# A change to a kernel

A Trainium2 kernel in raw Bass. Each change is traced through the code before it is run; then its result is given, and at the end why.

## The inputs

From the reference program:

~~~python
D_MODEL = 1024
BATCH = 1
SEQ = 128
DEPTH = 2
DEC_BATCH = 1
DEC_SEQ = 512
PAST_LEN = 128
GRID_W = 64
D_MIX = D_MODEL
SSD_WIDTH = D_MIX // 2
SSD_HEAD_DIM = 64
SSD_HEADS = SSD_WIDTH // SSD_HEAD_DIM
SSD_GROUPS = 2
SSD_STATE = 64
SSD_CONV = 5
SSD_CHUNK = 128
SSD_XBC = SSD_WIDTH + 2 * SSD_GROUPS * SSD_STATE
MLA_WIDTH = D_MIX - SSD_WIDTH
MLA_V_DIM = 64
MLA_HEADS = MLA_WIDTH // MLA_V_DIM
MLA_NOPE_DIM = 64
MLA_ROPE_DIM = 32
MLA_Q_RANK = 384
MLA_KV_RANK = 256
ROPE_THETA = 10000.0
Q_BLOCK = 128
D_FF = 2816
N_EXPERTS = 8
TOP_K = 2
D_FF_EXPERT = 1408
N_DENSE_LAYERS = (DEPTH + 1) // 2
N_MOE_LAYERS = DEPTH // 2
N_MOD = 6
EPS = 1e-6
IN_COLS = SSD_WIDTH + SSD_XBC + 2 * SSD_HEADS + MLA_Q_RANK + MLA_KV_RANK + MLA_ROPE_DIM
kernel_name = "hybrid_ssd_mla_prefix_diffusion_step"
~~~

The reference program's inputs, by name, type and shape:

~~~text
x_prompt: float32 [1, 128, 1024]
x_sample: float32 [1, 512, 1024]
cache_ckv: float32 [1, 2, 128, 256]
cache_krope: float32 [1, 2, 128, 32]
state_ssm: float32 [1, 2, 2, 8, 64, 64]
c: float32 [1, 1024]
c_ctx: float32 [1024]
w_mod: float32 [2, 1024, 6144]
b_mod: float32 [2, 6144]
norm_pre_mix: float32 [2, 1024]
norm_post_mix: float32 [2, 1024]
norm_pre_ffn: float32 [2, 1024]
norm_post_ffn: float32 [2, 1024]
w_in: float32 [2, 1024, 1968]
conv_w: float32 [2, 5, 768]
conv_b: float32 [2, 768]
dt_bias: float32 [2, 2, 8]
a_log: float32 [2, 2, 8]
d_skip: float32 [2, 8]
ssd_norm: float32 [2, 512]
q_norm: float32 [2, 384]
w_uq: float32 [2, 384, 768]
kv_norm: float32 [2, 256]
w_ukv: float32 [2, 256, 1024]
mla_norm: float32 [2, 512]
w_out: float32 [2, 1024, 1024]
ffn_w_gate: float32 [1, 1024, 2816]
ffn_w_up: float32 [1, 1024, 2816]
ffn_w_down: float32 [1, 2816, 1024]
moe_router: float32 [1, 1024, 8]
moe_w_gate: float32 [1, 8, 1024, 1408]
moe_w_up: float32 [1, 8, 1024, 1408]
moe_w_down: float32 [1, 8, 1408, 1024]
~~~

## The kernel

This version passes the check below. Parts that the changes do not touch are left out, as marked.

~~~python
# ... lines 1 to 3 stand in the diff
F32 = mybir.dt.float32
F32R = mybir.dt.float32r
U32 = mybir.dt.uint32
ALU = mybir.AluOpType
ACT = mybir.ActivationFunctionType
AX_X = mybir.AxisListType.X
P = 128
D = 1024
KD = D // P
LAT = 512
CTX = 128
T = LAT + CTX
# ... lines 16 to 19 left out
SSDW, NH, HD, NG, NS = 512, 8, 64, 2, 64
XBC = SSDW + 2 * NG * NS
XF = XBC // P
TAPS = 5
PADW = 2 + LAT + 2 + 2 + CTX + 2
QR, KVR, ROPE, NOPE, VD = 384, 256, 32, 64, 64
# ... lines 26 to 32 left out
C_KR = C_KV + KVR
IN_COLS = C_KR + ROPE
NMOD = 6
FE = 1408
FT = FE // P
NE = 8
# ... lines 39 to 44 stand in the diff
        self.base = 0
        self.sent = 0
    def up(self, n=1):
        self.sent += n
        return self.sem, n
    def at(self, n):
        return self.sem, self.base + n
    def close(self):
        self.base, self.sent = self.base + self.sent, 0
# ... lines 54 to 57 left out
class Program:
    def __init__(self, nc, io, ctx):
        self.nc, self.io, self.ctx = nc, io, ctx
# ... lines 61 to 64 left out
        sb = self.sb
        self.psum = ctx.enter_context(nc.psum_tensor("psum", [P, 8, 512], F32))
        self.x = sb("x", [P, TB, D])
        self.ident = sb("ident", [P, P])
        self.ones = sb("ones", [P, P])
# ... lines 70 to 79 stand in the diff
        self.rstd = sb("rstd", [P, TB])
    def sb(self, name, shape, dt=F32, ctx=None):
        return (ctx or self.ctx).enter_context(self.nc.sbuf_tensor(name, shape, dt))
    def sig(self, name):
        if name not in self.signals:
            self.signals[name] = self.free.pop() if self.free else Signal(self.nc, self.ctx, name)
        return self.signals[name]
    def close_stage(self):
        for s in self.signals.values():
            s.close()
# ... lines 90 to 92 left out
def chained(signal):
    count = [0]
    def link(eng, ins):
        count[0] += 1
# ... lines 97 to 133 stand in the diff
QK = KD // QUARTERS
MM_STEPS = 2
UNIT_STEPS = MM_STEPS + 1
class Modulation:
    def __init__(self, p, units, bank, own, tag, ring):
        self.p, self.units, self.bank, self.ring = p, units, bank, ring
# ... lines 140 to 143 left out
        self.landed = [p.sig(f"weights_landed{r}") for r in range(ring)]
# ... lines 145 to 147 left out
        self.quarters = range(QUARTERS * len(units))
    def load(self, sp):
        for i in self.quarters:
            (l, u), q = self.units[i // QUARTERS], i % QUARTERS
# ... lines 152 to 159 stand in the diff
            pe.wait_ge(*self.row_out.at(n + 1))
            for j in range(UNIT // P):
                last = pe.transpose(p.psum[:, self.bank, j * P:(j + 1) * P], self.row[:, j * P:(j + 1) * P], p.ident[:])
# ... lines 163 to 166 left out
        for q in range(2):
            i = QUARTERS * n + 2 * kind + q
            pe.wait_ge(*self.landed[i % self.ring].at(16 * (i // self.ring + 1)))
# ... lines 170 to 177 left out
    def on_vector(self, dve, step):
        p, (kind, n) = self.p, self.steps[step]
        l, u = self.units[n]
        if kind == MM_STEPS - 1:
            dve.wait_ge(*self.used.at(MM_STEPS * (n + 1)))
            dve.tensor_copy(self.row[:], p.psum[:, self.bank, :]).then_inc(*self.row_out.up())
        elif kind == "t":
            dve.wait_ge(*self.turned.at(n + 1))
            per = UNIT // P
            groups = p.psum[:, self.bank].rearrange("p (m g c) -> p m c g", m=per, g=QUARTERS)[:, :, 0:2, :]
            dve.tensor_reduce(self.sums[:], groups, AX_X, ALU.add).then_inc(*self.summed.up())
# ... lines 189 to 192 left out
    def vectors(self, dve, link, l, which, kinds):
        p = self.p
        if self.units:
            dve.wait_ge(*self.taken.at(len(self.units)))
        if "scale" in kinds:
            scale = p.mod[:, l, (3 * which + 1) * KD:(3 * which + 2) * KD, :]
            link(dve, dve.scalar_tensor_tensor(
                out=p.scale_in[:, l, which], in0=scale, scalar=1.0,
                in1=p.gains[:, l, 2 * which].to_broadcast([P, KD, 2]), op0=ALU.add, op1=ALU.mult))
        if "gate" in kinds:
            gate = p.mod[:, l, (3 * which + 2) * KD:(3 * which + 3) * KD, :]
            link(dve, dve.tensor_tensor(p.gate_out[:, l, which], gate,
# ... lines 205 to 219 stand in the diff
        p.silu_wide = p.sb("silu_wide_first", [P, KD, 32], ctx=own)
        junk = p.sb("fm_junk", [P, D], ctx=own)
# ... lines 222 to 257 stand in the diff
    dg, tr, ev, far_ev, hi_done, lo_done = (p.sig(n) for n in (
        "pn_diagonal", "pn_turned", "pn_evicted", "pn_far_out", "weights_hi", "weights_lo"))
    with ExitStack() as own:
        diagonal = p.sb(f"pn_diagonal{l}{which}", [P, 2, P], ctx=own)
        hf = p.sb(f"pn_h{l}{which}", [P, 2, KD, P], ctx=own) if split else None
        with nc.Block() as block:
            if weights:
                @block.sync
                def _(sp):
                    for i in range(2):
                        weights.load(sp, i)
# ... lines 269 to 275 left out
            def _(act):
                for b in range(TB):
# ... lines 278 to 281 left out
                    for k in range(KD // 2, KD):
                        last = act.activation(home(b, k), turned(b, k), ACT.Identity, scale=p.scale_in[:, l, which, k, s:s + 1],
                                              bias=p.mod[:, l, 3 * which * KD + k, s:s + 1])
# ... lines 285 to 292 left out
            def _(pe):
                for b in range(TB):
                    pe.wait_ge(*dg.at(b + 1))
                    if b >= 4:
                        pe.wait_ge(*ev.at(b - 3))
                        pe.wait_ge(*far_ev.at(b - 3))
                    for k in range(KD):
                        last = pe.matmul(turned(b, k), p.x[:, b, k * P:(k + 1) * P], diagonal[:, b % 2],
                                         start=True, stop=True)
                    last.then_inc(*tr.up())
            if clear is not None:
                @block.gpsimd
                def _(pool):
                    pool.memset(clear, 0.0)
            @block.vector
            def _(dve):
                def spread(b):
                    if b >= 2:
                        dve.wait_ge(*tr.at(b - 1))
                    dve.tensor_scalar(diagonal[:, b % 2], p.ident[:], p.rstd[:, b:b + 1], None, ALU.mult).then_inc(*dg.up())
# ... lines 313 to 336 left out
def squares_of(p, act, b, junk, ready, squared):
    act.wait_ge(*ready)
    act.activation(junk, p.x[:, b], ACT.Square, accum_out=p.stat[:, b:b + 1]).then_inc(*squared.up())
    act.wait_ge(*squared.at(b + 1))
def deviations(p, dve, squared, mean, root):
    dve.wait_ge(*squared.at(TB))
    dve.tensor_scalar(p.stat[:], p.stat[:], 1.0 / D, EPS, ALU.mult, ALU.add).then_inc(*mean.up())
    dve.wait_ge(*root.at(1))
    dve.reciprocal(p.rstd[:], p.rstd[:])
def root_of_means(p, act, mean, root):
    act.wait_ge(*mean.at(1))
    act.activation(p.rstd[:], p.stat[:], ACT.Sqrt).then_inc(*root.up())
class InWeights:
# ... lines 350 to 355 stand in the diff
        self.hi = p.sb(f"win_hi{l}", [P, 2, KD * self.WIDEST], F32R, ctx=ctx)
        self.lo = p.sb(f"win_lo{l}", [P, 2, KD * self.WIDEST], F32R, ctx=ctx)
        own = p.stream_signals
        self.landed, (self.hi_done, self.lo_done) = own[0:2], own[2:4]
    def view(self, tile, i):
        lo, hi = self.PIECES[i]
        return tile[:, i % 2, 0:KD * (hi - lo)]
    def by_block(self, tile, i):
        return self.view(tile, i).rearrange("p (k c) -> p k c", k=KD)
    def load(self, sp, i):
# ... lines 366 to 373 stand in the diff
    def split_lo(self, pool, i):
        pool.wait_ge(*self.hi_done.at(i + 1))
        pool.tensor_tensor(self.view(self.lo, i), self.view(self.raw, i), self.view(self.hi, i).bitcast(F32),
                           ALU.subtract).then_inc(*self.lo_done.up())
# ... lines 378 to 384 stand in the diff
    feature_pieces = XF // 2
    pieces = range(len(w.PIECES))
    groups = [(i, 2 * i + f, half) for i in range(feature_pieces) for f in range(2) for half in range(2)] + \
# ... lines 388 to 404 stand in the diff
                    row = io[name][l].rearrange("a b -> (a b)") if name != "d_skip" else io[name][l]
                    sp.dma_start(t[name][:], row.partition_broadcast(P)).then_inc(*small_ahead.up(16))
# ... lines 407 to 412 left out
            def _(pool):
                pool.memset(pad[:, :, 0:2], 0.0)
                pool.memset(pad[:, :, 2 + LAT:6 + LAT], 0.0)
                pool.memset(pad[:, :, PADW - 2:PADW], 0.0).then_inc(*pads.up())
                for i in pieces[1:]:
                    w.split_lo(pool, i)
            @block.scalar
            def _(act):
                def silu(f):
                    act.wait_ge(*conv_done.at(f + 1))
# ... lines 423 to 429 stand in the diff
                    w.split_hi(act, i)
                    for f in range(max(2 * i - 3, 0), min(2 * i - 1, XF)):
                        silu(f)
                for g, (i, b, _) in enumerate(groups):
                    if g >= by_vector:
                        lo, hi = w.PIECES[i]
                        act.wait_ge(*mm.at(g + 1))
                        act.activation(t["z"][:, b, lo:hi], p.psum[:, g % 8, 0:hi - lo], ACT.Silu).then_inc(*z_out.up())
# ... lines 438 to 454 left out
                    last.then_inc(*mm.up())
            @block.vector
# ... lines 457 to 463 stand in the diff
                        lo, hi = w.PIECES[i]
                        for c0, c1, tile in homes:
# ... lines 466 to 478 left out
                    if j >= 2:
                        dve.wait_ge(*silu_done.at(j - 1))
# ... lines 481 to 487 left out
                    ins.then_inc(*conv_done.up())
# ... lines 489 to 492 left out
def stage_ssd(p, l, t):
    nc, io = p.nc, p.io
    small, st_in = p.sig("ssd_small_ahead"), p.sig("ssd_state_ahead")
    dve_c = p.sig("dve_chain")
# ... lines 497 to 508 left out
    with ExitStack() as own:
        def sb(name, shape):
            return p.sb(f"ssd_{name}{l}", shape, ctx=own)
# ... lines 512 to 515 left out
        da, el, bias = sb("da", by_way), sb("el", by_way), sb("bias", by_way)
# ... lines 517 to 540 left out
        def by_block(tile):
            return tile.rearrange("p d b h -> p b d h")
        with nc.Block() as block:
            @block.sync
            def _(sp):
                mod.load(sp)
                sp.wait_ge(*fin_out.at(1))
                for d in range(2):
                    for g in range(2):
                        sp.dma_start(io["new_ssm"][0, l, d, 4 * g:4 * g + 4].rearrange("(j h) q n -> (h q) j n", h=2),
                                     stl[:, d, :, g * NS:(g + 1) * NS]).then_inc(*fin_stored.up(16))
                sp.wait_ge(*fin_stored.at(64))
            @block.scalar
            def _(act):
                act.wait_ge(*small.at(0))
# ... lines 556 to 602 left out
            def _(pe):
# ... lines 604 to 608 left out
                for i, b in enumerate(turn_order):
# ... lines 610 to 613 left out
                    pe.transpose(p.psum[:, 5 + b // 4, (b % 4) * P:(b % 4 + 1) * P], xbc[:, 4, b * P:(b + 1) * P],
                                 p.ident[:]).then_inc(*turned.up())
# ... lines 616 to 695 left out
            def _(dve):
                link = chained(dve_c)
                dve.wait_ge(*small.at(0))
# ... lines 699 to 728 left out
                dve.tensor_tensor(by_block(bias[:]), natural(lnd), by_block(la), ALU.subtract).then_inc(*bias_ready.up())
# ... lines 730 to 746 left out
                def advance(n):
                    first = cdg[:, 0, n, :]
                    both = bass.AP(tensor=first.tensor, offset=first.offset,
# ... lines 750 to 801 left out
def stage_attention(p, l, t, slots=None):
    nc, io = p.nc, p.io
    w_in, gains_in, cache_in = p.sig("at_w_in"), p.sig("at_gains_in"), p.sig("at_cache_in")
    mean, root, rs = p.sig("at_mean"), p.sig("at_root"), p.sig("at_rstd")
# ... lines 806 to 812 left out
    dve_c = p.sig("dve_chain")
    QF, VF = QR // P, KVR // P
    with ExitStack() as own:
        def sb(name, shape):
# ... lines 817 to 823 stand in the diff
        stat, rstd = t["stat"], sb("rstd", [P, 2, TB])
        cqT = sb("cqT", [P, QF, T])
# ... lines 826 to 842 left out
        def keys_of(b):
            return (0, PAST + LAT) if b < LB else (PAST + LAT, KEYS)
# ... lines 845 to 852 stand in the diff
                sp.dma_start(past[:], io["cache_ckv"][0, l]).then_inc(*cache_in.up(16))
                sp.wait_ge(*zeroed.at(1))
                sp.dma_start(krt[:, 0, NOPE:QD], io["cache_krope"][0, l]).then_inc(*cache_in.up(16))
                sp.dma_start(wq[:], io["w_uq"][l].rearrange("(k p) f -> p k f", p=P)).then_inc(*w_in.up(16))
                sp.dma_start(wkv[:], io["w_ukv"][l].rearrange("(k p) f -> p k f", p=P)).then_inc(*w_in.up(16))
# ... lines 858 to 860 left out
                mod.load(sp)
                if slots:
                    sp.wait_ge(*zeroed.at(2))
                    for i in range(1, MAX_BLOCKS + 2):
                        sp.dma_start(slots["slots"][i * SL:(i + 1) * SL], zeros[:]).then_inc(slots["cleared"], 16)
                sp.wait_ge(*new_out.at(32))
            @block.gpsimd
            def _(pool):
                pool.memset(krt[:], 0.0).then_inc(*zeroed.up())
                if slots:
                    pool.memset(zeros[:], 0.0).then_inc(*zeroed.up())
            @block.scalar
            def _(act):
                act.wait_ge(*mean.at(1))
                act.activation(rstd[:], stat[:], ACT.Sqrt).then_inc(*root.up())
                for n, (b, h) in enumerate(items):
# ... lines 877 to 883 left out
                    act.activation(prob[:, n % 2, 0:hi - lo].rearrange("p (a k) -> p a k", a=2),
                                   p.psum[:, 2 * (n % 2):2 * (n % 2) + 2, 0:w], ACT.Exp,
                                   bias=mx[:, n % (2 * NH), 1:2], scale=SCALE,
                                   accum_out=total[:, b % 2, h:h + 1]).then_inc(*e_ready.up())
            @block.tensor
            def _(pe):
# ... lines 890 to 911 left out
                pe.wait_ge(*w_in.at(32))
# ... lines 913 to 994 left out
            def _(dve):
                link = chained(dve_c)
                def rotate(u, b, n):
                    def quarters(ap):
# ... lines 999 to 1009 left out
                dve.tensor_scalar(stat[:, 0], stat[:, 0], 1.0 / QR, EPS, ALU.mult, ALU.add)
                dve.tensor_scalar(stat[:, 1], stat[:, 1], 1.0 / KVR, EPS, ALU.mult, ALU.add).then_inc(*mean.up())
# ... lines 1012 to 1018 stand in the diff
                    dve.tensor_scalar(cq[:, b], cq[:, b], rstd[:, 0, b:b + 1], None, ALU.mult).then_inc(*kvn.up())
                dve.wait_ge(*zeroed.at(1))
# ... lines 1021 to 1107 left out
def gate_rows(p, pe, l, which, gr_ps, gr_ev, first_bank=0):
    for s in range(2):
        for k in range(KD):
            last = pe.matmul(p.psum[:, first_bank + 2 * s + k // 4, (k % 4) * P:(k % 4 + 1) * P],
                             p.gate_out[:, l, which, k, s:s + 1].to_broadcast([P, P]), p.ident[:], start=True, stop=True)
# ... lines 1113 to 1119 stand in the diff
    gr_ps, gr_ev, mm, sq2, m2, r2, res = (p.sig(n) for n in (
        "gate_ps", "gate_out", "out_ps", "out_squares", "out_mean", "out_root", "residual"))
    squared, x_mean, x_root = p.sig("x_squared"), p.sig("x_mean"), p.sig("x_root")
    dve_c = p.sig("dve_chain")
    with ExitStack() as own:
        def sb(name, shape):
            return p.sb(f"op_{name}{l}", shape, ctx=own)
# ... lines 1127 to 1133 stand in the diff
        yf = sb("yf", [P, 2, KD, P])
        y_hi, y_lo = (p.sb(f"op_y_{n}{l}", [P, 2, KD, P], F32R, ctx=own) for n in ("hi", "lo"))
        rows = sb("rows", [P, 2, D])
        upd = t["qkv_room"][:, 2 * KD * quarter:2 * KD * quarter + 2 * D].rearrange("p (r c) -> p r c", r=2)
        parts = (t["y_ssd"], t["o"])
# ... lines 1139 to 1152 stand in the diff
                pool.tensor_copy(w_hi[:, 0], raw[:, 0]).then_inc(*hi_done.up())
                for i in range(4):
                    pool.wait_ge(*hi_done.at(i + 1))
                    pool.tensor_tensor(w_lo[:, i], raw[:, i % 2], w_hi[:, i].bitcast(F32),
                                       ALU.subtract).then_inc(*lo_done.up())
            @block.scalar
            def _(act):
# ... lines 1160 to 1165 left out
                act.wait_ge(*mean.at(1))
                act.activation(rstd[:], stat[:], ACT.Sqrt).then_inc(*root.up())
                for b in range(TB):
# ... lines 1169 to 1172 left out
                    if 1 <= b < 4:
                        act.wait_ge(*landed[b % 2].at(16 * (b // 2 + 1)))
                        act.wait_ge(*hi_done.at(b))
                        act.activation(w_hi[:, b], raw[:, b % 2], ACT.Copy).then_inc(*hi_done.up())
# ... lines 1177 to 1217 left out
            def _(dve):
                link = chained(dve_c)
                dve.wait_ge(*gr_ps.at(1))
                dve.tensor_copy(rows[:].rearrange("p s (a c) -> p (s a) c", a=2), p.psum[:, 0:4]).then_inc(*gr_ev.up())
                dve.wait_ge(*sq.at(2 * TB))
# ... lines 1223 to 1229 stand in the diff
                        last = dve.tensor_scalar(yf[:, b % 2, k],
                                                 p.psum[:, 2 * (b % 2) + k // 4, (k % 4) * P:(k % 4 + 1) * P],
                                                 gain[:, k:k + 1], None, ALU.mult)
# ... lines 1233 to 1247 left out
def take_residual(p, dve, link, b, src, rows, upd, stat2, rstd2, sq2, m2, r2, res):
# ... lines 1249 to 1251 left out
    dve.tensor_scalar(stat2[:, b, 0:1], stat2[:, b, 0:1], 1.0 / D, EPS, ALU.mult, ALU.add).then_inc(*m2.up())
# ... lines 1253 to 1259 left out
SL = P
MAX_BLOCKS = (2 * T - NE) // SL + NE
SLOT_ROWS = (MAX_BLOCKS + 2) * SL
def stage_router(p, l, hT, r):
    nc, io = p.nc, p.io
    r_in, lg_ps, best, e2_done, turned_act, turned_dve, iota_done, pos_ps, ht_ps = (
        p.sig(n) for n in ("router_in", "router_ps", "router_best", "router_exp", "router_ht_act", "router_ht_dve",
                           "router_iota", "router_pos", "router_ht_ps"))
    mask_ready, strict_ready, slots_ready = p.sig("router_mask"), p.sig("router_strict"), p.sig("router_slots")
    x_kept = p.sig("router_x_kept")
    dve_c = p.sig("dve_chain")
    ht = r["ht"]
    with ExitStack() as own:
        def sb(name, shape, dt=F32):
            return p.sb(f"rt_{name}{l}", shape, dt, ctx=own)
# ... lines 1275 to 1286 left out
        before = sb("before", [P, MAX_BLOCKS, NE])
        eb, fresh = sb("eb", [P, MAX_BLOCKS]), sb("fresh", [P, MAX_BLOCKS])
        with nc.Block() as block:
            @block.sync
            def _(sp):
                sp.dma_start(wr[:], io["moe_router"][0].rearrange("(k p) e -> p k e", p=P)).then_inc(*r_in.up(16))
                sp.dma_start(r["kept_x"].rearrange("(b p) d -> p b d", p=P), p.x[:]).then_inc(*x_kept.up(16))
                sp.wait_ge(*r_in.at(16))
                sp.wait_ge(*x_kept.at(16))
            @block.gpsimd
            def _(pool):
# ... lines 1298 to 1300 left out
                pool.tensor_tensor(strict[:], p.tri[:, 0], p.ident[:], ALU.subtract).then_inc(*strict_ready.up())
# ... lines 1302 to 1304 left out
                pool.wait_ge(r["cleared"], 16 * (MAX_BLOCKS + 1))
# ... lines 1306 to 1334 left out
            def _(act):
                for b in range(TB):
                    act.wait_ge(*ht_ps.at(b + 1))
                    act.activation(ht[:, b, 0:512], p.psum[:, 4 + 2 * (b % 2)], ACT.Copy).then_inc(*turned_act.up())
                act.wait_ge(*best.at(1))
                act.activation(e2[:], diff[:], ACT.Exp).then_inc(*e2_done.up())
            @block.vector
            def _(dve):
# ... lines 1343 to 1355 left out
                for b in range(TB):
                    dve.wait_ge(*ht_ps.at(b + 1))
                    dve.tensor_copy(ht[:, b, 512:D], p.psum[:, 5 + 2 * (b % 2)]).then_inc(*turned_dve.up())
# ... lines 1359 to 1388 left out
G_PIECES = 2 * FT
PIECES = G_PIECES + KD
# ... lines 1391 to 1410 left out
def stage_sparse_experts(p, l, r):
    nc, io = p.nc, p.io
# ... lines 1413 to 1419 left out
    x_in, x_turned, he_hi_done, he_lo_done = sem("ex_x_in"), sem("ex_x_turned"), sem("ex_he_hi"), sem("ex_he_lo")
    y_out, y_stored = sem("ex_y_out"), sem("ex_y_stored")
    credit = {lo_done: SPLIT, piece_done: N, hid: 2, whole_done: WG, ht_done: 1, x_turned: 1}
    with ExitStack() as own:
        def sb(name, shape, dt=F32):
            return p.sb(f"ex_{name}{l}", shape, dt, ctx=own)
        own_raw = N - TB
        raw = sb("raw", [P, own_raw, D])
# ... lines 1428 to 1445 left out
        with nc.Block() as block:
            @block.sync
            def _(sp):
# ... lines 1449 to 1451 left out
                with sp.Fori(0, MAX_BLOCKS) as b:
                    with sp.If(b < n):
# ... lines 1454 to 1456 left out
                        sp.dma_start(xg[:], slot_rows((b + 1) * SL)).then_inc(*x_in.up(16))
# ... lines 1458 to 1464 left out
                sp.dma_start(xg[:], slot_rows((n + 1) * SL)).then_inc(*x_in.up(16))
            @block.scalar
            def _(act):
# ... lines 1468 to 1475 left out
                act.dma_start(r["slots"][0:SL], ysb[:]).then_inc(*y_stored.up(16))
# ... lines 1477 to 1522 left out
            def _(pe):
# ... lines 1524 to 1532 left out
                with pe.Fori(0, MAX_BLOCKS) as b:
                    with pe.If(b < n):
# ... lines 1535 to 1546 left out
                        for i, (g, q) in enumerate(GROUP_PIECES):
# ... lines 1548 to 1552 left out
                            for j in range(deep):
                                k = q * deep + j
                                cols = slice(j * width, (j + 1) * width)
# ... lines 1556 to 1562 left out
                        for f in range(FT):
# ... lines 1564 to 1571 left out
                            for half in range(2):
                                cols = slice(half * 512, (half + 1) * 512)
# ... lines 1574 to 1628 left out
def stage_combine(p, l, r):
    nc, io = p.nc, p.io
# ... lines 1631 to 1634 left out
    dve_c = p.sig("dve_chain")
    with ExitStack() as own:
        def sb(name, shape):
            return p.sb(f"co_{name}{l}", shape, ctx=own)
        got = sb("got", [P, TB, 2, D])
        junk, rows, upd = sb("junk", [P, 512]), sb("rows", [P, 2, D]), sb("upd", [P, 2, D])
# ... lines 1641 to 1645 left out
            def _(pool):
                pool.wait_ge(r["y_last"], 16)
                for b in range(TB):
                    for j in range(2):
                        pool.indirect_dma_start(
                            out=got[:, b, j], out_offset=None, in_=r["slots"],
                            in_offset=bass.IndirectOffsetOnAxis(ap=r["slot"][:, j, b:b + 1], axis=0)
                            ).then_inc(*fetched[b].up(16))
            @block.sync
            def _(sp):
                sp.dma_start(p.x[:], r["kept_x"].rearrange("(b p) d -> p b d", p=P)).then_inc(*x_back.up(16))
                for b in range(TB):
                    sp.wait_ge(*res.at(b + 1))
                    out = io["y_sample"][0, b * P:(b + 1) * P] if b < LB else io["y_prompt"][0]
                    sp.dma_start(out, p.x[:, b]).then_inc(*stored.up(16))
                sp.wait_ge(*stored.at(16 * TB))
            @block.scalar
            def _(act):
                for b in range(TB):
                    act.wait_ge(*mixed.at(b + 1))
                    for half in range(2):
                        act.activation(junk[:], mix(b)[:, half], ACT.Square,
                                       accum_out=stat2[:, b, half:half + 1]).then_inc(*sq2.up())
                        act.wait_ge(*sq2.at(2 * b + half + 1))
                    act.wait_ge(*m2.at(b + 1))
                    act.activation(rstd2[:, b:b + 1], stat2[:, b, 0:1], ACT.Sqrt).then_inc(*r2.up())
            @block.tensor
            def _(pe):
                gate_rows(p, pe, l, 1, gr_ps, gr_ev)
# ... lines 1675 to 1691 left out
def stage_dense(p, l, hi, lo, acc):
    nc, io = p.nc, p.io
    halves_ff = 2
    sem = lambda name: p.ctx.enter_context(nc.semaphore(f"{name}{l}"))
# ... lines 1696 to 1699 left out
    with ExitStack() as own:
        def sb(name, shape, dt=F32):
            return p.sb(f"ex_{name}{l}", shape, dt, ctx=own)
        raw = sb("raw", [P, 2, FE])
# ... lines 1704 to 1714 left out
        with nc.Block() as block:
            @block.sync
            def _(sp):
                with sp.Fori(0, halves_ff) as e:
                    for i in range(PIECES):
                        sp.wait_ge(lo_done, (e + 1) * PIECES + i - 1)
                        sp.dma_start(raw[:, i % 2, 0:size(i)].rearrange("p (k c) -> p k c", c=P),
                                     source(e, i)).then_inc(raw_in[i % 2], 16)
            @block.scalar
            def _(act):
                with act.Fori(0, halves_ff) as e:
                    for i in range(PIECES):
                        act.wait_ge(raw_in[i % 2], e * (8 * PIECES) + 16 * (i // 2 + 1))
                        act.wait_ge(piece_done, (e + 1) * PIECES + last_user(SLOT, i) + 1)
                        act.activation(wh[:, SLOT[i], 0:size(i)], raw[:, i % 2, 0:size(i)], ACT.Copy).then_inc(hi_done, 1)
                        f = (i - 3) // 2
                        if i % 2 == 1 and 0 <= f < FT:
                            act.wait_ge(piece_done, (e + 1) * PIECES + 2 * f + 1)
                            act.wait_ge(taken, (e + 1) * PIECES + 2 * f)
                            act.activation(sg[:].rearrange("p (a c) -> p a c", a=2),
                                           p.psum[:, 2 * PAIR[2 * f]:2 * PAIR[2 * f] + 2, 0:HT],
                                           ACT.Silu).then_inc(gate_act, 1)
            @block.gpsimd
            def _(pool):
                with pool.Fori(0, halves_ff) as e:
                    for i in range(PIECES):
                        pool.wait_ge(hi_done, e * PIECES + i + 1)
                        ins = pool.tensor_tensor(wl[:, SLOT[i], 0:size(i)], raw[:, i % 2, 0:size(i)],
                                                 wh[:, SLOT[i], 0:size(i)].bitcast(F32), ALU.subtract)
                        ins.then_inc(lo_done, 1)
            @block.tensor
            def _(pe):
                pe.wait_ge(zeroed, 1)
                with pe.Fori(0, halves_ff) as e:
                    for i in range(PIECES):
                        pe.wait_ge(lo_done, (e + 1) * PIECES + i + 1)
                        pe.wait_ge(taken, (e + 1) * PIECES + last_user(PAIR, i) + 1)
# ... lines 1752 to 1755 left out
                        for k in range(steps):
                            cols = slice(k * P, (k + 1) * P)
# ... lines 1758 to 1764 left out
            def _(dve):
                dve.memset(sg[:, 0:1], 0.0).then_inc(lo_done, PIECES)
                dve.memset(sg[:, 1:2], 0.0).then_inc(piece_done, PIECES)
                dve.memset(sg[:, 2:3], 0.0).then_inc(taken, PIECES)
                dve.engine_nop().then_inc(zeroed, 1)
                with dve.Fori(0, halves_ff) as e:
                    links = 0
                    def link(ins):
                        nonlocal links
                        links += 1
                        ins.then_inc(chain, 1)
                        dve.wait_ge(chain, e * n_link + links)
                    for i in range(PIECES):
                        if i < G_PIECES and i % 2 == 0:
                            continue
                        dve.wait_ge(piece_done, (e + 1) * PIECES + i + 1)
# ... lines 1781 to 1795 left out
def stage_ffn_out(p, l, acc, token_major):
    nc, io = p.nc, p.io
    gr_ps, gr_ev, mm, sq2, m2, r2, res = (p.sig(n) for n in (
        "gate_ps", "gate_out", "out_ps", "out_squares", "out_mean", "out_root", "residual"))
    squared, x_mean, x_root = p.sig("x_squared"), p.sig("x_mean"), p.sig("x_root")
    dve_c = p.sig("dve_chain")
    with ExitStack() as own:
        def sb(name, shape):
            return p.sb(f"fo_{name}{l}", shape, ctx=own)
        junk, rows, upd = sb("junk", [P, D]), sb("rows", [P, 2, D]), sb("upd", [P, 2, D])
# ... lines 1806 to 1827 left out
            def _(pe):
                gate_rows(p, pe, l, 1, gr_ps, gr_ev)
                for b in range(0 if token_major else TB):
                    if b >= 2:
                        pe.wait_ge(*res.at(b - 1))
                    for k in range(KD):
                        last = pe.transpose(p.psum[:, 4 + 2 * (b % 2) + k // 4, (k % 4) * P:(k % 4 + 1) * P],
                                            acc[:, k, b * P:(b + 1) * P], p.ident[:])
                    last.then_inc(*mm.up())
            @block.vector
            def _(dve):
                link = chained(dve_c)
                dve.wait_ge(*gr_ps.at(1))
                link(dve, dve.tensor_copy(rows[:].rearrange("p s (a c) -> p (s a) c", a=2), p.psum[:, 0:4]))
                for b in range(TB):
                    take_residual(p, dve, link, b, source(b), rows, upd,
                                  stat2, rstd2, sq2, m2, r2, res)
                deviations(p, dve, squared, x_mean, x_root)
    p.close_stage()
def build(nc, io):
    with ExitStack() as ctx:
        p = Program(nc, io, ctx)
        slot_dram = nc.dram_tensor("slots", (SLOT_ROWS, D), F32, kind="Internal").ap()
        slots = {"slots": slot_dram}
        for name in ("cleared", "dispatched", "y_last"):
# ... lines 1853 to 1859 stand in the diff
                def sb(name, shape, where=mixer):
                    return p.sb(f"mx_{name}{l}", shape, ctx=where)
                t = {"z": sb("z", [P, TB, SSDW]), "dtcq": sb("dtcq", [P, TB, 2 * NH + QR]),
                     "ckr": sb("ckr", [P, TB, KVR + ROPE]),
# ... lines 1864 to 1906 left out
def rope_tables():
    import numpy as np
    rows = LAT // 64
    row = np.repeat(np.arange(rows, dtype=np.float32), 64)
# ... lines 1911 to 1917 left out
def expert_pieces(gate, up):
    import numpy as np
    g, u = gate.reshape(NE, KD, P, FE), up.reshape(NE, KD, P, FE)
    out = []
    for lo, hi, deep in GROUPS:
        both = np.concatenate([g[..., lo:hi], u[..., lo:hi]], axis=-1)
# ... lines 1924 to 1929 stand in the diff
    import numpy as np
    import concourse.bacc as _bacc
    from concourse.bass_utils import run_bass_kernel_spmd as _run
# ... lines 1933 to 1938 stand in the diff
        io[name] = nc.dram_tensor(name, a.shape, mybir.dt.from_np(a.dtype), kind="ExternalInput").ap()
    for name, shape in _OUTS.items():
        io[name] = nc.dram_tensor(f"out_{name}", shape, F32, kind="ExternalOutput").ap()
# ... lines 1942 to 1944 left out
~~~

## The check

Each version is built for the chip and then run in the instruction-level simulator with its race detector on. The run must end, and the outputs must be finite and agree with the reference within bounds. A version can fail by a data race, a semaphore race, a deadlock, NaN or inf, wrong values, a read of memory that it has not written, or a refusal by the build. The simulator fills memory that was never written with NaN and refuses most reads of bytes that still belong to an earlier tile.

## Change 1, to the kernel above

~~~diff
--- before.py
+++ after.py
@@ -1,3 +1,4 @@
+import itertools
 from contextlib import ExitStack
 import concourse.bass as bass
 from concourse import mybir
@@ -39,6 +40,10 @@
 EPS = 1e-6
 SCALE = float(QD) ** -0.5
 FAR = -1e30
+VECTORS = (("b_mod", NMOD * KD), ("gains", 4 * KD), ("conv_taps", XF * TAPS), ("conv_bias", XF), ("q_norm", QR // P),
+           ("group_norms", KD))
+LAYER_COLS = sum(n for _, n in VECTORS)
+VECTOR_COLS = 2 * KD + 2 * LAYER_COLS
 class Signal:
     def __init__(self, nc, ctx, name):
         self.sem = ctx.enter_context(nc.semaphore(name))
@@ -70,10 +75,18 @@
         self.tri = sb("tri", [P, 2, P])
         self.far = sb("far", [P, 2, P])
         self.far_r, self.ident_r = sb("far_r", [P, 2, P], F32R), sb("ident_r", [P, P], F32R)
-        self.silu_c = sb("silu_c", [P, KD, 2])
+        self.vectors = sb("vectors_sb", [P, VECTOR_COLS])
+        self.silu_c = self.vectors[:, 0:2 * KD].rearrange("p (k s) -> p k s", k=KD)
         self.mod = sb("mod", [P, 2, NMOD * KD, 2])
-        self.b_mod = sb("b_mod_t", [P, 2, NMOD * KD])
-        self.gains = sb("gains", [P, 2, 4, KD])
+        by_layer = self.vectors[:, 2 * KD:].rearrange("p (l c) -> p l c", l=2)
+        views, at = {}, 0
+        for name, n in VECTORS:
+            views[name] = by_layer[:, :, at:at + n]
+            at += n
+        self.b_mod = views["b_mod"]
+        self.gains = views["gains"].rearrange("p l (j k) -> p l j k", j=4)
+        self.conv_taps = views["conv_taps"].rearrange("p l (f t) -> p l f t", f=XF)
+        self.conv_bias, self.q_norm, self.group_norms = views["conv_bias"], views["q_norm"], views["group_norms"]
         self.scale_in = sb("scale_in", [P, 2, 2, KD, 2])
         self.gate_out = sb("gate_out", [P, 2, 2, KD, 2])
         self.stat = sb("stat", [P, TB])
@@ -97,37 +110,6 @@
         ins.then_inc(*signal.up())
         eng.wait_ge(*signal.at(count[0]))
     return link
-def stage_setup(p):
-    nc, io = p.nc, p.io
-    c_in = p.sig("c_in")
-    consts, pool_chain, silu_done = p.sig("consts"), p.sig("pool_chain"), p.sig("silu_done")
-    with nc.Block() as block:
-        @block.sync
-        def _(sp):
-            with nc.allow_non_contiguous_dma(reason="2048 conditioning values, one per partition row"):
-                sp.dma_start(p.silu_c[:, :, 0], io["c"].rearrange("o (k p) -> p (o k)", p=P)).then_inc(*c_in.up(16))
-                sp.dma_start(p.silu_c[:, :, 1], io["c_ctx"].rearrange("(k p) -> p k", p=P)).then_inc(*c_in.up(16))
-        @block.gpsimd
-        def _(pool):
-            link = chained(pool_chain)
-            pool.memset(p.ident[:], 0.0)
-            pool.memset(p.ones[:], 1.0)
-            pool.memset(p.tri[:], 1.0)
-            link(pool, pool.memset(p.far[:], 0.0))
-            pool.affine_select(out=p.ident[:], in_=p.ident[:], compare_op=ALU.not_equal, fill=1.0, base=0,
-                               pattern=[[-1, P]], channel_multiplier=1)
-            for tile, fill in ((p.tri, 0.0), (p.far, FAR)):
-                pool.affine_select(out=tile[:, 0], in_=tile[:, 0], compare_op=ALU.is_ge, fill=fill, base=0,
-                                   pattern=[[1, P]], channel_multiplier=-1)
-                last = pool.affine_select(out=tile[:, 1], in_=tile[:, 1], compare_op=ALU.is_ge, fill=fill, base=0,
-                                          pattern=[[-1, P]], channel_multiplier=1)
-            last.then_inc(*consts.up())
-        @block.scalar
-        def _(act):
-            act.wait_ge(*c_in.at(32))
-            act.activation(p.silu_c[:], p.silu_c[:], ACT.Silu).then_inc(*silu_done.up())
-            act.wait_ge(*silu_done.at(1))
-    p.close_stage()
 UNIT = 512
 UNITS = NMOD * D // UNIT
 QUARTERS = 4
@@ -152,8 +134,8 @@
             if i >= self.ring:
                 sp.wait_ge(*self.used.at((i - self.ring) // 2 + 1))
             sp.dma_start(self.w[:, i % self.ring].rearrange("p (k f) -> p k f", k=QK),
-                         self.p.io["w_mod"][l, q * QK * P:(q + 1) * QK * P, u * UNIT:(u + 1) * UNIT].rearrange(
-                             "(k p) f -> p k f", p=P)).then_inc(*self.landed[i % self.ring].up(16))
+                         self.p.io["w_mod"][l, u, q].rearrange("p (k f) -> p k f", k=QK)
+                         ).then_inc(*self.landed[i % self.ring].up(16))
     def on_tensor(self, pe, step):
         p, (kind, n) = self.p, self.steps[step]
         if kind == "t":
@@ -205,15 +187,16 @@
                                         p.gains[:, l, 2 * which + 1].to_broadcast([P, KD, 2]), ALU.mult))
 def pad_conditioning(p, link, dve, ready):
     link(dve, dve.memset(p.silu_wide[:], 0.0))
-    dve.tensor_copy(p.silu_wide[:, :, 0:2], p.silu_c[:]).then_inc(*ready.up())
+    dve.tensor_copy(p.silu_wide[:, :, 0:2], p.silu_c).then_inc(*ready.up())
 def modulation_units(l):
     first = 2 * D // UNIT
     units = [(l, u) for u in range(first, UNITS)] + ([(1, u) for u in range(first)] if l == 0 else [])
     return units[0:2 + TB], units[2 + TB:]
 def stage_first_modulation(p):
     nc, io = p.nc, p.io
-    x_in, small, dve_c = p.sig("x_in"), p.sig("mod_small"), p.sig("dve_chain")
-    wide_ready = p.sig("silu_wide_ready")
+    x_in, vectors_in, dve_c = p.sig("x_in"), p.sig("vectors_in"), p.sig("dve_chain")
+    consts, pool_chain, silu_done, wide_ready = (p.sig(n) for n in (
+        "consts", "pool_chain", "silu_done", "silu_wide_ready"))
     squared, mean, root = p.sig("x_squared"), p.sig("x_mean"), p.sig("x_root")
     with ExitStack() as own:
         mod = Modulation(p, [(0, u) for u in range(2 * D // UNIT)], 0, own, "first", 8)
@@ -222,36 +205,51 @@
         with nc.Block() as block:
             @block.sync
             def _(sp):
+                sp.dma_start(p.vectors[:], io["vectors"]).then_inc(*vectors_in.up(16))
                 mod.load(sp)
+            @block.gpsimd
+            def _(pool):
+                link = chained(pool_chain)
+                pool.memset(p.ident[:], 0.0)
+                pool.memset(p.ones[:], 1.0)
+                pool.memset(p.tri[:], 1.0)
+                link(pool, pool.memset(p.far[:], 0.0))
+                pool.affine_select(out=p.ident[:], in_=p.ident[:], compare_op=ALU.not_equal, fill=1.0, base=0,
+                                   pattern=[[-1, P]], channel_multiplier=1)
+                for tile, fill in ((p.tri, 0.0), (p.far, FAR)):
+                    pool.affine_select(out=tile[:, 0], in_=tile[:, 0], compare_op=ALU.is_ge, fill=fill, base=0,
+                                       pattern=[[1, P]], channel_multiplier=-1)
+                    last = pool.affine_select(out=tile[:, 1], in_=tile[:, 1], compare_op=ALU.is_ge, fill=fill, base=0,
+                                              pattern=[[-1, P]], channel_multiplier=1)
+                last.then_inc(*consts.up())
             @block.scalar
             def _(act):
-                with nc.allow_non_contiguous_dma(reason="bias and gains, feature-major"):
-                    for l in range(2):
-                        act.dma_start(p.b_mod[:, l], io["b_mod"][l].rearrange("(k p) -> p k", p=P)).then_inc(*small.up(16))
-                        for j, name in enumerate(("norm_pre_mix", "norm_post_mix", "norm_pre_ffn", "norm_post_ffn")):
-                            act.dma_start(p.gains[:, l, j], io[name][l].rearrange("(k p) -> p k", p=P)
-                                          ).then_inc(*small.up(16))
                 act.dma_start(p.x[:, 0:LB], io["x_sample"].rearrange("o (b p) d -> p (o b) d", p=P)).then_inc(*x_in.up(16))
                 act.dma_start(p.x[:, LB], io["x_prompt"].rearrange("o p d -> p (o d)")).then_inc(*x_in.up(16))
+                act.wait_ge(*vectors_in.at(16))
+                act.activation(p.silu_c, p.silu_c, ACT.Silu).then_inc(*silu_done.up())
                 for b in range(TB):
                     squares_of(p, act, b, junk[:], x_in.at(32), squared)
                 root_of_means(p, act, mean, root)
             @block.tensor
             def _(pe):
                 pe.wait_ge(*wide_ready.at(1))
+                pe.wait_ge(*consts.at(1))
                 for step in range(len(mod.steps)):
                     mod.on_tensor(pe, step)
             @block.vector
             def _(dve):
                 link = chained(dve_c)
-                pad_conditioning(p, link, dve, wide_ready)
+                link(dve, dve.memset(p.silu_wide[:], 0.0))
+                dve.wait_ge(*consts.at(1))
                 dve.tensor_copy(p.far_r[:], p.far[:])
                 dve.tensor_copy(p.ident_r[:], p.ident[:])
-                dve.wait_ge(*small.at(160))
+                dve.wait_ge(*silu_done.at(1))
+                dve.tensor_copy(p.silu_wide[:, :, 0:2], p.silu_c).then_inc(*wide_ready.up())
+                deviations(p, dve, squared, mean, root)
                 for step in range(len(mod.steps)):
                     mod.on_vector(dve, step)
                 mod.vectors(dve, link, 0, 0, ("scale",))
-                deviations(p, dve, squared, mean, root)
     p.close_stage()
 def stage_pre_norm(p, l, which, hT, split=None, weights=None, clear=None):
     nc = p.nc
@@ -350,6 +348,7 @@
     PIECES = [(SSDW + f * P, SSDW + (f + 2) * P) for f in range(0, XF, 2)] + \
              [(C_DT, (C_DT + IN_COLS) // 2), ((C_DT + IN_COLS) // 2, IN_COLS), (0, SSDW // 2), (SSDW // 2, SSDW)]
     WIDEST = max(hi - lo for lo, hi in PIECES)
+    OFFSETS = [0, *itertools.accumulate(hi - lo for lo, hi in PIECES)]
     def __init__(self, p, l, raw_room, ctx):
         self.p, self.l = p, l
         self.raw = raw_room[:, 0:2 * KD * self.WIDEST].rearrange("p (r c) -> p r c", r=2)
@@ -366,8 +365,8 @@
         lo, hi = self.PIECES[i]
         if i >= 2:
             sp.wait_ge(*self.lo_done.at(i - 1))
-        sp.dma_start(self.by_block(self.raw, i), self.p.io["w_in"][self.l, :, lo:hi].rearrange(
-            "(k p) f -> p k f", p=P)).then_inc(*self.landed[i % 2].up(16))
+        sp.dma_start(self.by_block(self.raw, i), self.p.io["w_in"][
+            self.l, :, KD * self.OFFSETS[i]:KD * self.OFFSETS[i + 1]].rearrange("p (k f) -> p k f", k=KD)).then_inc(*self.landed[i % 2].up(16))
     def split_hi(self, act, i):
         act.wait_ge(*self.landed[i % 2].at(16 * (i // 2 + 1)))
         act.activation(self.view(self.hi, i), self.view(self.raw, i), ACT.Copy).then_inc(*self.hi_done.up())
@@ -378,7 +377,7 @@
 def stage_in_proj(p, l, w, h_hi, h_lo, t):
     nc, io = p.nc, p.io
     mm, ev, pads, padded = p.sig("win_ps"), p.sig("win_evicted"), p.sig("win_pads"), p.sig("conv_padded")
-    small, conv_done, silu_done = p.sig("ssd_small"), p.sig("conv_done"), p.sig("conv_silu_done")
+    conv_done, silu_done = p.sig("conv_done"), p.sig("conv_silu_done")
     dve_c = p.sig("dve_chain")
     z_out, small_ahead, state_ahead = p.sig("win_z_out"), p.sig("ssd_small_ahead"), p.sig("ssd_state_ahead")
     homes = [(C_DT, C_KV, t["dtcq"]), (C_KV, IN_COLS, t["ckr"])]
@@ -388,17 +387,13 @@
              [(i, b, None) for i in pieces[feature_pieces:] for b in range(TB)]
     by_vector = sum(w.PIECES[i][0] >= SSDW for i, _, _ in groups)
     with ExitStack() as own:
-        cw, cb = p.sb(f"conv_taps{l}", [P, XF, TAPS], ctx=own), p.sb(f"conv_bias{l}", [P, XF], ctx=own)
+        cw, cb = p.conv_taps[:, l], p.conv_bias[:, l]
         pad = p.sb(f"conv_pad{l}", [P, 2, PADW], ctx=own)
         acc = p.sb(f"conv_acc{l}", [P, 2, PADW - 4], ctx=own)
         xbc = t["xbc"]
         with nc.Block() as block:
             @block.sync
             def _(sp):
-                with nc.allow_non_contiguous_dma(reason="small per-channel vectors"):
-                    for k in range(TAPS):
-                        sp.dma_start(cw[:, :, k], io["conv_w"][l, k].rearrange("(f p) -> p f", p=P)).then_inc(*small.up(16))
-                    sp.dma_start(cb[:], io["conv_b"][l].rearrange("(f p) -> p f", p=P)).then_inc(*small.up(16))
                 for i in pieces[2:]:
                     w.load(sp, i)
                 for name in ("dt_bias", "a_log", "d_skip"):
@@ -423,7 +418,6 @@
                     act.activation(xbc[:, f, 0:LAT], acc[:, f % 2, 0:LAT], ACT.Silu, bias=cb[:, f:f + 1])
                     act.activation(xbc[:, f, LAT:T], acc[:, f % 2, 4 + LAT:4 + LAT + CTX], ACT.Silu,
                                    bias=cb[:, f:f + 1]).then_inc(*silu_done.up())
-                act.wait_ge(*small.at(16 * (TAPS + 1)))
                 for i in pieces[1:]:
                     if i >= 2:
                         act.wait_ge(*mm.at(sum(g[0] <= i - 2 for g in groups)))
@@ -457,7 +451,6 @@
             def _(dve):
                 link = chained(dve_c)
                 dve.wait_ge(*pads.at(1))
-                dve.wait_ge(*small.at(16 * (TAPS + 1)))
                 for g, (i, j, half) in enumerate(groups[0:by_vector]):
                     dve.wait_ge(*mm.at(g + 1))
                     if half is None:
@@ -817,7 +810,7 @@
             return p.sb(f"at_{name}{l}", shape, ctx=own)
         wq = sb("wq", [P, QF, NH * QD])
         wkv = sb("wkv", [P, VF, NH * (NOPE + VD)])
-        gq, kvrow = sb("gq", [P, QF]), sb("kvrow", [P, KVR])
+        gq, kvrow = p.q_norm[:, l], sb("kvrow", [P, KVR])
         cos, sin = sb("cos", [P, LB, ROPE]), sb("sin", [P, LB, ROPE])
         past = sb("past", [P, KVR])
         krt = sb("krt", [P, KB, QD])
@@ -845,8 +838,6 @@
         with nc.Block() as block:
             @block.sync
             def _(sp):
-                with nc.allow_non_contiguous_dma(reason="one gain per partition"):
-                    sp.dma_start(gq[:], io["q_norm"][l].rearrange("(k p) -> p k", p=P)).then_inc(*gains_in.up(16))
                 sp.dma_start(kvrow[:], io["kv_norm"][l].partition_broadcast(P)).then_inc(*gains_in.up(16))
                 sp.dma_start(cos[:], io["rope_cos"].rearrange("(b p) r -> p b r", p=P)).then_inc(*gains_in.up(16))
                 sp.dma_start(sin[:], io["rope_sin"].rearrange("(b p) r -> p b r", p=P)).then_inc(*gains_in.up(16))
@@ -1012,7 +1003,7 @@
                 dve.wait_ge(*root.at(1))
                 dve.reciprocal(rstd[:], rstd[:]).then_inc(*rs.up())
                 dve.wait_ge(*rs.at(1))
-                dve.wait_ge(*gains_in.at(64))
+                dve.wait_ge(*gains_in.at(48))
                 for b in range(TB):
                     dve.scalar_tensor_tensor(out=ck[:, b], in0=ck[:, b], scalar=rstd[:, 1, b:b + 1], in1=kvrow[:],
                                              op0=ALU.mult, op1=ALU.mult)
@@ -1113,7 +1104,7 @@
     last.then_inc(*gr_ps.up())
 def stage_out_proj(p, l, t):
     nc, io = p.nc, p.io
-    landed, small = [p.sig(f"weights_landed{i}") for i in range(2)], p.sig("wo_small")
+    landed = [p.sig(f"weights_landed{i}") for i in range(2)]
     hi_done, lo_done, y_out = p.sig("weights_hi"), p.sig("weights_lo"), p.sig("yt_out")
     sq, mean, root, rs, yn, tr, ev = (p.sig(n) for n in (
         "pn_squares", "pn_mean", "pn_root", "pn_rstd", "pn_scaled", "pn_turned", "pn_evicted"))
@@ -1127,7 +1118,7 @@
         quarter = D // 4
         raw = t["qkv_room"][:, 0:2 * KD * quarter].rearrange("p (r k c) -> p r k c", r=2, k=KD)
         w_hi, w_lo = (p.sb(f"op_w_{n}{l}", [P, 4, KD, quarter], F32R, ctx=own) for n in ("hi", "lo"))
-        gain = sb("gain", [P, KD])
+        gain = p.group_norms[:, l]
         junk = sb("junk", [P, D])
         stat, rstd = sb("stat", [P, TB, 2]), sb("rstd", [P, TB, 2])
         stat2, rstd2 = sb("stat2", [P, TB, 2]), sb("rstd2", [P, TB])
@@ -1139,14 +1130,11 @@
         with nc.Block() as block:
             @block.sync
             def _(sp):
-                with nc.allow_non_contiguous_dma(reason="one gain per partition"):
-                    sp.dma_start(gain[:, 0:4], io["ssd_norm"][l].rearrange("(k p) -> p k", p=P)).then_inc(*small.up(16))
-                    sp.dma_start(gain[:, 4:8], io["mla_norm"][l].rearrange("(k p) -> p k", p=P)).then_inc(*small.up(16))
                 for i in range(4):
                     if i >= 2:
                         sp.wait_ge(*lo_done.at(i - 1))
-                    sp.dma_start(raw[:, i % 2], io["w_out"][l, :, i * quarter:(i + 1) * quarter].rearrange(
-                        "(k p) f -> p k f", p=P)).then_inc(*landed[i % 2].up(16))
+                    sp.dma_start(raw[:, i % 2], io["w_out"][l, i].rearrange(
+                        "p (k f) -> p k f", k=KD)).then_inc(*landed[i % 2].up(16))
             @block.gpsimd
             def _(pool):
                 pool.wait_ge(*landed[0].at(16))
@@ -1223,7 +1211,6 @@
                 dve.tensor_scalar(stat[:], stat[:], 1.0 / 512, EPS, ALU.mult, ALU.add).then_inc(*mean.up())
                 dve.wait_ge(*root.at(1))
                 dve.reciprocal(rstd[:], rstd[:]).then_inc(*rs.up())
-                dve.wait_ge(*small.at(32))
                 def take_turned(b):
                     dve.wait_ge(*tr.at(b + 1))
                     for k in range(KD):
@@ -1853,7 +1840,6 @@
             slots[name] = ctx.enter_context(nc.semaphore(f"slots_{name}"))
         for b in range(TB):
             p.sig(f"co_fetched{b}")
-        stage_setup(p)
         stage_first_modulation(p)
         for l in range(2):
             with ExitStack() as mixer:
@@ -1924,6 +1910,28 @@
         both = both.reshape(NE, KD // deep, deep, P, 2 * (hi - lo)).transpose(0, 1, 3, 2, 4)
         out.append(both.reshape(NE, KD // deep, P, D))
     return np.ascontiguousarray(np.concatenate(out, axis=1))
+def by_partition(v):
+    import numpy as np
+    return np.ascontiguousarray(v.reshape(v.shape[:-1] + (v.shape[-1] // P, P)).swapaxes(-1, -2))
+def small_vectors(a):
+    import numpy as np
+    both = np.stack([a.pop("c")[0], a.pop("c_ctx")])
+    cols = [by_partition(both).transpose(1, 2, 0).reshape(P, 2 * KD)]
+    b_mod, conv_w, conv_b, q_norm = (by_partition(a.pop(n)) for n in ("b_mod", "conv_w", "conv_b", "q_norm"))
+    gains = [by_partition(a.pop(n)) for n in ("norm_pre_mix", "norm_post_mix", "norm_pre_ffn", "norm_post_ffn")]
+    groups = [by_partition(a.pop(n)) for n in ("ssd_norm", "mla_norm")]
+    for l in range(2):
+        taps = conv_w[l].transpose(1, 2, 0).reshape(P, XF * TAPS)
+        cols += [b_mod[l], *(g[l] for g in gains), taps, conv_b[l], q_norm[l], *(g[l] for g in groups)]
+    return np.ascontiguousarray(np.concatenate(cols, axis=1))
+def projection_pieces(a):
+    import numpy as np
+    rows = a["w_in"].reshape(2, KD, P, IN_COLS).transpose(0, 2, 1, 3)
+    a["w_in"] = np.concatenate([rows[..., lo:hi].reshape(2, P, KD * (hi - lo)) for lo, hi in InWeights.PIECES], axis=2)
+    quarters = a["w_out"].reshape(2, KD, P, 4, D // 4).transpose(0, 3, 2, 1, 4)
+    a["w_out"] = np.ascontiguousarray(quarters.reshape(2, 4, P, KD * D // 4))
+    units = a["w_mod"].reshape(2, QUARTERS, QK, P, UNITS, UNIT).transpose(0, 4, 1, 3, 2, 5)
+    a["w_mod"] = np.ascontiguousarray(units.reshape(2, UNITS, QUARTERS, P, QK * UNIT))
 _OUTS = {"y_prompt": (1, CTX, D), "y_sample": (1, LAT, D), "new_ckv": (1, 2, CTX, KVR),
          "new_krope": (1, 2, CTX, ROPE), "new_ssm": (1, 2, 2, NH, HD, NS)}
 def kernel(**inputs):
@@ -1933,6 +1941,8 @@
     nc = _bacc.Bacc("TRN2", target_bir_lowering=False, num_devices=1)
     arrays = {k: np.ascontiguousarray(v) for k, v in inputs.items()}
     arrays["rope_cos"], arrays["rope_sin"] = rope_tables()
+    arrays["vectors"] = small_vectors(arrays)
+    projection_pieces(arrays)
     arrays["moe_gate_up"] = expert_pieces(arrays.pop("moe_w_gate")[0], arrays.pop("moe_w_up")[0])
     io = {}
     for name, a in arrays.items():
~~~

### Trace

1. Hunks in order.
- The import adds `itertools`. `VECTORS`, `LAYER_COLS` and `VECTOR_COLS` are new.
- `Program.__init__` replaces the tiles `silu_c`, `b_mod` and `gains` with views of one tile, `vectors_sb`, and adds views for taps, conv bias, q norm and group norms.
- `stage_setup` goes.
- `Modulation.load` reads `w_mod[l, u, q]`. `pad_conditioning` drops a `[:]`.
- `stage_first_modulation` gains the vectors DMA, the Pool constants, the Silu, new waits on `consts` and `silu_done`, and an earlier `deviations`.
- `InWeights` gains `OFFSETS` and a re-laid `w_in`.
- `stage_in_proj` loses six small DMAs and two waits on `small`.
- `stage_attention` loses the `gq` DMA, and 64 becomes 48.
- `stage_out_proj` loses two gain DMAs and `small.at(32)`, and reads `w_out[l, i]`.
- `build` drops `stage_setup`. Host packers `small_vectors` and `projection_pieces` are added.

2. Column counts. One layer has 48 + 32 + 30 + 6 + 3 + 8 = 127 columns, so `VECTOR_COLS` = 16 + 254 = 270. The host concatenates 16 columns, then per layer `b_mod[l]` 48, four gains of 8, taps 30, `conv_b` 6, `q_norm` 3, groups 4 + 4. That is 270 columns in the order of `VECTORS`, so the DMA shapes agree.

3. Are the values at the right columns?
- `by_partition` reshapes to (..., n/128, 128) and swaps, so column k of partition p is element k*128+p, the old "(k p) -> p k".
- Conditioning: (2,128,8) transposed (1,2,0) is (128,8,2), and the view "p (k s) -> p k s" puts s innermost, matching.
- Taps: (5,128,6) transposed is (128,6,5), matching "(f t)" with f=XF.
- Gains run pre_mix, post_mix, pre_ffn, post_ffn, the order of the removed loop.
- Group norms: SSD takes 0:4 and MLA 4:8, as in the removed DMAs.

4. `w_in`. Widths are 256, 256, 256, 344, 344, 256, 256, giving `OFFSETS` 0, 256, 512, 768, 1112, 1456, 1712, 1968. The generator's outer iterable `PIECES` is evaluated in the class scope, so the name resolves. Host block i is (2, P, 8*width), concatenated in the same order. Piece 0 reads columns 0:2048, piece 3 reads 6144:8896, and piece 6 reads 13696:15744, the last column. `by_block` gives [P, 8, width] on the destination. Row k*128+p lands at (p, k), as before.

5. `w_out` and `w_mod`. `w_out` becomes (2,4,P,8*256), and `[l, i]` split by k=8 fits `raw[:, i % 2]` of [P,8,256]. `w_mod` becomes (2,12,4,128,2*512); `[l,u,q]` split by QK=2 gives [128,2,512], the destination's shape. Old row q*256+k*128+p is host axis (q,k,p). First `u=0,q=0` and last `u=11,q=3` stay in bounds.

6. First modulation, ordering of the vectors. Sync issues `sp.dma_start(p.vectors[:], io["vectors"]).then_inc(*vectors_in.up(16))`. ScalarE runs `act.wait_ge(*vectors_in.at(16))` before the in-place Silu. Could VectorE read `p.b_mod` or `p.gains` before they land? It waits only on `silu_done`. That increment belongs to an activation issued after the wait for the full 16, and the Trainium skill's DMA page says the full 16 means all data landed. The chain DMA, ScalarE, VectorE holds, and the first gains read in `mod.vectors` comes after it. Silu writes columns 0:16 only, while gains sit above.

7. Constants in the same block. Removing `stage_setup` removes its block end, so readers of `ident` and `far` need a wait. PE has `pe.wait_ge(*consts.at(1))` before its first transpose, and VectorE has the same before copying `p.far` and `p.ident`. `consts` is raised only by the last of five `affine_select`s, on `far[:, 1]`. Does that cover `ident`, written four instructions earlier? The skill's GPSIMD page says each core starts N+1 as it finishes its share of N and completion needs all eight cores, with writes drained; so the last completion implies each core has passed the earlier ones. It warns only about a following Pool instruction reading another core's partitions. The selects read what the memsets wrote, and `link(pool, pool.memset(p.far[:], 0.0))` waits after all four memsets. Each select reads and writes its own slice at the same address.

8. `silu_wide`. The memset goes through `link`, which waits for its own completion. VectorE then waits `silu_done` and copies two columns with `wide_ready`. PE waits `wide_ready` before any matmul.

9. Can the earlier `deviations` deadlock? VectorE waits `squared.at(5)`. ScalarE raises it after `x_in.at(32)` and its Silu, neither waiting on VectorE. VectorE raises `mean`, ScalarE does Sqrt and raises `root`, VectorE does the reciprocal. PE may already be running step 0 and stops at VectorE's `row_out`, which comes after. Sync may fill eight ring slots and stop on `used`, which PE raises. No cycle. The `reciprocal` of `rstd` carries no increment; it is still inside the block, and its reader `spread` belongs to a later stage, past the block's end.

10. Removed waits elsewhere. In `stage_in_proj` `small` guarded only `cw` and `cb`, now resident views since the first stage; no printed `ssd_small` use remains. Attention: remaining `gains_in` increments are `kvrow`, `cos`, `sin`, 48 in all, and the wait is 48. Had it stayed 64 it would have hung. `stage_out_proj`: both `small` DMAs and the wait go together.

11. Legality of views. `p.gains[:, l, 2 * which].to_broadcast([P, KD, 2])` is still a [P,8] pattern, now at a layer stride of 127 elements, with offsets on 4-byte boundaries. `cb[:, f:f + 1]` is a [P,1] pointer from partition 0. `p.silu_c` is already an access pattern, so dropping `[:]` fits. The uses in left-out lines of `p.b_mod`, `cw` and `gq` are not visible.

12. Signals and space. The `co_fetched` signals, made before the stages, now close with first modulation. The lines that recycle signals are left out, but these names go through `sig`, each with its own base. Persistent SBUF grows 1080 − 704 = 376 bytes per partition; the total cannot be formed.

13. Weighing. No printed line gives a wrong index, lost wait or cycle. The riskiest new access is PE and VectorE reading `ident` in the block that builds it; `pe.wait_ge(*consts.at(1))` and its VectorE twin close it. The residual risk is the unseen space total and unseen uses of the views. The forecast is that the check passes.

Verdict before the run: it passes the check (chance of passing: 87 in 100).

### Result

The version failed with a data race.

~~~text
RaceCondition: Single-core race (core 0)
WRITE(op_y_lo1) without proper synchronization with prior op READ(at_zeros1) that updates slots_cleared to 288, but this WRITE only waited on slots_cleared >= 0. The prior op is SDMA packets on HWDGE queue of SP (qSPDynamicHW) engines 0,1,2,3,4,5,6,7,8,9,10,11,12,13,14,15 (#232 on engine 0).
Prior Instruction I-9665 :  SP DMACopy out=[dt.float32@slots_set+2359296:[[1024, 128], [1, 1024]]] in=[dt.float32@at_zeros1_set:[[1024, 128], [1, 1024]]] queue=qSPDynamicHW mode=Copy oob_is_err=True cce_op=AluOpType.bypass single_packet=False ant_dge_precooked=True  update:S[slots_cleared]+=16
Current Instruction I-11842 : DVE TensorTensor wait:S[dve_chain]>=310 out=[dt.float32r@op_y_lo1_set:[[2048, 128], [1, 1024]]] in=[dt.float32@op_yf1_set:[[2048, 128], [1, 1024]], dt.float32@op_y_hi1_set:[[2048, 128], [1, 1024]]] op=AluOpType.subtract  update:S[yt_out]++1
~~~

## Trying a fix

The prior access is the last clearing DMA of `stage_attention`: offset 2359296 is 18 * SL * D, so i = 18, and 18 * 16 = 288. It reads `zeros`; `stage_out_proj` then writes `op_y_lo1` over those bytes. The printed attention code never waits on `cleared`; the router does, too late. Removing `dve.wait_ge(*small.at(32))` set this off: the two gain DMAs followed the clears on SP's queue and covered 128 partitions, so their writes came after the clears' reads in each ring, and VectorE's wait inherited that order. Step 10 took it to guard only `gain`. A repair must have the reads known finished before the bytes of `zeros` are overwritten. SP's own wait inside attention protects every later tile, whatever the layout; a wait in `stage_out_proj` would cover only one reader.

~~~diff
--- before.py
+++ after.py
@@ -855,4 +855,5 @@
                     for i in range(1, MAX_BLOCKS + 2):
                         sp.dma_start(slots["slots"][i * SL:(i + 1) * SL], zeros[:]).then_inc(slots["cleared"], 16)
+                    sp.wait_ge(slots["cleared"], 16 * (MAX_BLOCKS + 1))
                 sp.wait_ge(*new_out.at(32))
             @block.gpsimd
~~~

SP now ends its attention work only after all 18 clears have raised `cleared` to 288, so the block end puts their reads before `op_y_lo1`. The loop runs from 1 to 18 and the router expects the same count. SP has issued every clear before it waits, so no cycle arises, and no tile or semaphore is added. A second race that lost its cover with the removed DMAs could still show in later stages, but their printed waits stand unchanged. Chance of passing: 90 in 100.

The patched version passed the check.

The pass confirms that awaiting all 18 clears inside `stage_attention` is enough; the patched version was not run on a chip. It cures the fault and keeps the whole change. It gives up the overlap of the clears with `stage_out_proj`. The try's "would cover only one reader" is a slip: VectorE writes the reused bytes.

## Why change 1 failed

Compute may overwrite a tile's bytes only once every DMA that reads them is known to have finished reading. The protection before the change was a side effect: within one ring a later packet's write comes after an earlier packet's read, so the wait for the gains also proved that the clears had read. The Trainium skill's DMA page makes the completion semaphore the ordering an author has. On a chip the hazard is real: a late clear could store `y_lo` values in the slots.

The trace in hindsight. Step 10 went wrong: "`stage_out_proj`: both `small` DMAs and the wait go together." That is true of the diff, but the step took the removal to be safe and did not ask which earlier reads on the SP queue that wait also proved finished.

No step visited the clear loop in `stage_attention`. In the failing version the printed wait after it was only `sp.wait_ge(*new_out.at(32))`. A list of the SP DMAs with no printed wait by the end of that block would have included the clears. `stage_out_proj` allocates its `op_` tiles in a new `ExitStack`, so reuse of the bytes was to be suspected.

With `small.at(32)` gone, the later SP transfers in that stage, the `w_out` loads, are awaited in the printed lines by Pool and ScalarE; VectorE's printed lines have no such wait. Step 13's "no printed line gives a wrong index, lost wait or cycle" is therefore false, and so is its claim that the residual risk is "the unseen space total and unseen uses of the views". The patched version adds the missing wait beside the clears. The recounts of 270 columns (step 2), 48 as the full count of `gains_in` (step 10) and 376 bytes (step 12) hold.

To carry over. When a change deletes a wait on a DMA, with or without the DMA itself, list the earlier DMAs on the same queue whose source or destination is freed at a stage's end. Check that whatever reuses those bytes is still ordered after each of them, for instance by a wait for its own completion or by a wait for the full count of a later DMA on the same queue that writes through the same rings.
